# A change to a kernel

A Trainium2 kernel in raw Bass. Each change is traced through the code before it is run; then its result is given, and at the end why.

## The inputs

From the reference program:

~~~python
D_MODEL = 1024
BATCH = 1
SEQ = 512
DEPTH = 2
DEC_BATCH = 8
DEC_SEQ = 1
PAST_LEN = 4096
PAGE_SIZE = 128
D_MIX = 2 * D_MODEL
CONV_WIDTH = 4
CHUNK = 64
NORM_EPS = 1e-6
SSD_WIDTH = D_MIX // 2
SSD_HEAD_DIM = 64
SSD_HEADS = SSD_WIDTH // SSD_HEAD_DIM
SSD_GROUPS = 2
SSD_HPG = SSD_HEADS // SSD_GROUPS
SSD_STATE = 128
SSD_CONV_DIM = SSD_WIDTH + 2 * SSD_GROUPS * SSD_STATE
RET_WIDTH = D_MIX // 4
RET_HEADS = 4
RET_HEAD_DIM = RET_WIDTH // RET_HEADS
ROPE_BASE = 10000.0
LRU_WIDTH = D_MIX // 4
LRU_BLOCKS = 8
LRU_BLOCK_DIM = LRU_WIDTH // LRU_BLOCKS
LRU_C = 8.0
IN_WIDTH = SSD_WIDTH + SSD_CONV_DIM + SSD_HEADS + 4 * RET_WIDTH + 2 * LRU_WIDTH
PEER_KEYS = 128
PEER_EXPERTS = PEER_KEYS * PEER_KEYS
PEER_HEADS = 8
PEER_TOPK = 16
PEER_QUERY_DIM = 256
PEER_HALF = PEER_QUERY_DIM // 2
PEER_TOKEN_BLOCK = 256
kernel_name = 'hymba_ssd_retnet_rglru_peer_step'
~~~

The reference program's inputs, by name, type and shape:

~~~text
x_prompt: float32 [1, 512, 1024]
x_sample: float32 [8, 1, 1024]
state_ssd: float32 [2, 8, 16, 128, 64]
state_ssd_conv: float32 [2, 8, 3, 1536]
state_ret: float32 [2, 8, 4, 128, 128]
state_lru: float32 [2, 8, 512]
state_lru_conv: float32 [2, 8, 3, 512]
norm1_w: float32 [2, 1024]
w_in: float32 [2, 1024, 5648]
ssd_conv_w: float32 [2, 4, 1536]
ssd_conv_b: float32 [2, 1536]
ssd_dt_bias: float32 [2, 16]
ssd_a_log: float32 [2, 16]
ssd_d: float32 [2, 16]
ssd_norm_w: float32 [2, 1024]
lru_conv_w: float32 [2, 4, 512]
lru_conv_b: float32 [2, 512]
lru_wa: float32 [2, 8, 64, 64]
lru_ba: float32 [2, 512]
lru_wi: float32 [2, 8, 64, 64]
lru_bi: float32 [2, 512]
lru_lambda: float32 [2, 512]
w_out: float32 [2, 2048, 1024]
norm2_w: float32 [2, 1024]
peer_wq: float32 [2, 1024, 2048]
peer_keys: float32 [2, 8, 2, 128, 128]
peer_u: float32 [2, 16384, 1024]
peer_v: float32 [2, 16384, 1024]
final_norm_w: float32 [1024]
~~~

## The kernel

This version passes the check below. Parts that the changes do not touch are left out, as marked.

~~~python
from contextlib import ExitStack
import numpy as np
import concourse.bass as bass
from concourse import mybir
F32 = mybir.dt.float32
U32 = mybir.dt.uint32
ACT = mybir.ActivationFunctionType
ALU = mybir.AluOpType
AX = mybir.AxisListType
DEPTH, D, SEQ, NS = 2, 1024, 512, 8
T = SEQ + NS
HALF = T // 2
PAST = 4096
EPS = 1e-6
KT = D // 128
H_SSD, P_SSD, N_SSD = 16, 64, 128
H_RET, D_RET = 4, 128
KEYS, H_PEER, TOPK = 128, 8, 16
HC = 2 * H_PEER
SLOTS = H_PEER * TOPK
CH = 128
NCH = SEQ // CH
XBC, XR, KV, Q, Z, G, GATE = 0, 12, 16, 24, 28, 36, 40
NT = 44
Y_SSD, Y_RET, MIX = 16, 24, 28
UNITS = NT + 16 + 16
RING = 4
TILES_L = 1 + NT + 8 + 16
TT = T // 5
NBLK = T // TT
UBUF = 6
VBUF = 10
GRP = 2
NG = SLOTS // GRP
EXPERTS = KEYS * KEYS
ND = 4
STEPS = 73
EXP_AT = 76
ROWS_AT = 32
C_N1, C_N2, C_CW, C_CB, C_D, C_NW, C_BA, C_BI, C_LAM, NCOL = 0, 8, 16, 80, 96, 104, 112, 116, 120, 124
K_COS, K_SIN, K_PERM, K_ID, K_MASK, K_DM, K_GAM, K_TE, K_IOTA, K_ONE, K_FW, NCST = np.cumsum(
    [0, T, T, 128, 128, 128, 4 * CH, 4 * CH, 4, 128, 128, 8]).tolist()
CHEAD = 16
GAMMA_CH = [float((1.0 - 2.0 ** (-5 - h)) ** CH) for h in range(H_RET)]
GAMMA = [float(1.0 - 2.0 ** (-5 - h)) for h in range(H_RET)]
SCALE = D_RET ** -0.5
def decoder_step(nc, x, w, wdt, keys, u_tab, v_tab, cols, heads, cbuf, h0, wblk, s_ssd, s_ret, cst,
                 y, o_ssd_p, o_ret_p, o_tail, o_cbuf, o_lru, o_ssd_s, o_ret_s):
    with ExitStack() as ctx:
        def sb(name, shape):
            return ctx.enter_context(nc.sbuf_tensor(name, shape, F32))
        def sem(name):
            return ctx.enter_context(nc.semaphore(name))
        xT = sb("xT", [128, KT, T])
        hT = sb("hT", [128, KT, T])
        ring = sb("ring", [128, RING, 8, 128])
        C = sb("C", [128, NCST])
        mask = ctx.enter_context(nc.sbuf_tensor("mask", [128, 2, 128], mybir.dt.bfloat16))
# ... lines 59 to 68 left out
        c8 = sb("c8", [128, 6, 4])
        nA = sb("nA", [H_SSD, 1])
        PN = NT * T
        AN = PN + 11360
        AR = sb("AR", [128, AN])
        P = AR[:, 0:PN].rearrange("p (i t) -> p i t", t=T)
        top = [PN]
        def take(shape):
            n = int(np.prod(shape))
            ap = AR[:, top[0]:top[0] + n]
            top[0] += n
            assert top[0] <= AN, (top[0], AN)
            if len(shape) == 2:
                ap = ap.rearrange("p (a b) -> p a b", b=shape[1])
            if len(shape) == 3:
                ap = ap.rearrange("p (a b c) -> p a b c", b=shape[1], c=shape[2])
            return ap
# ... lines 86 to 98 left out
        S = take((H_SSD, P_SSD))
        Sr = take((H_RET, D_RET))
        top[0] = PN
# ... lines 102 to 106 left out
        top[0] = PN
        RW = H_SSD * P_SSD + H_SSD + H_RET * D_RET
# ... lines 109 to 111 left out
        sr_s_t = [take((H_RET, D_RET)) for _ in range(RING)]
        ab_s = take((H_SSD,))
        sdt = take((H_SSD,))
        rows_kept = take((4, T))
        R_CUM, R_NCUM, R_DT, R_TE = range(4)
        def row(i):
            return (rows_kept[0:H_SSD, i, :] if i < 4 else rows_tmp[0:H_SSD, i - 4, :])
        top[0] = PN + T
        rr, la, lt = (take((4, T)) for _ in range(3))
        top[0] = 0
# ... lines 122 to 132 left out
        pick = take((2, SLOTS))
# ... lines 134 to 140 left out
        dots = take((SLOTS,))
        act_d = take((SLOTS,))
        cf = take((SLOTS,))
        u_buf = [take((D,)) for _ in range(UBUF)]
        v_buf = [take((D,)) for _ in range(VBUF - RING)]
        v_buf += [ring[:, i, :, :].rearrange("p b c -> p (b c)") for i in range(RING)]
        PS = ctx.enter_context(nc.psum_tensor("PS", [128, 8, 512], F32))
        ident, ones = C[:, K_ID:K_ID + 128], C[:, K_ONE:K_ONE + 128]
        iota = C[:, K_IOTA:K_IOTA + 128]
        def halves(bank):
            return PS[:, bank:bank + 2, 0:HALF]
        def two(ap):
            return ap.rearrange("p (h t) -> p h t", h=2)
        def hs(i):
            return slice(i * HALF, (i + 1) * HALF)
# ... lines 156 to 160 left out
        raw, dt_raw = sem("raw"), sem("dt_raw")
        conv, act_x, mixin = sem("conv"), sem("act_x"), sem("mixin")
        rot_p, rot_x = sem("rot_p"), sem("rot_x")
# ... lines 164 to 168 left out
        ck_seg, ck_exp, ck_m = sem("ck_seg"), sem("ck_exp"), sem("ck_m")
        ck_y, ck_yr, ck_ye = sem("ck_y"), sem("ck_yr"), sem("ck_ye")
        ck_st, ck_S, st_p = sem("ck_st"), sem("ck_S"), sem("st_p")
        s_t, s_tk = sem("s_t"), sem("s_tk")
        s_rm, s_bc, s_new = sem("s_rm"), sem("s_bc"), sem("s_new")
        s_y, s_ye = sem("s_y"), sem("s_ye")
        ld_s, st_s = ([sem(f"{n}_s{i}") for i in range(RING)] for n in ("ld", "st"))
# ... lines 176 to 179 left out
        states_out, small_out = sem("states_out"), sem("small_out")
# ... lines 181 to 184 left out
        ld_ur = [sem(f"ld_ur{i}") for i in range(UBUF)]
        ld_vr = [sem(f"ld_vr{i}") for i in range(VBUF)]
        e_dot, e_act, e_cf, e_dg, e_mm = (sem(f"e_{n}") for n in ("dot", "act", "cf", "dg", "mm"))
        y_cp, y_tp, m_acc = sem("y_cp"), sem("y_tp"), sem("m_acc")
        st_y = sem("st_y")
        passed = sem("passed")
        v_seq, a_seq = sem("v_seq"), sem("a_seq")
        def apart(eng):
            eng.sem_inc(passed, 1)
        class Order:
            def __init__(self, eng, s):
                self.eng, self.s, self.n, self.settled = eng, s, 0, 0
            def restart(self):
                assert self.settled == self.n
                apart(self.eng)
                self.eng.sem_clear(self.s)
                self.n = self.settled = 0
            def mark(self, ins):
                ins.then_inc(self.s, 1)
                self.n += 1
            def settle(self):
                self.eng.wait_ge(self.s, self.n)
                self.settled = self.n
            def then(self, ins):
                self.mark(ins)
                self.settle()
        block = ctx.enter_context(nc.Block())
        @block.sync
        def _(sp):
            sp.dma_start(xT[:, :, :], x).then_inc(ld_x, 16)
            sp.dma_start(C[:, :], cst).then_inc(ld_x, 16)
            for s, n in ((w_free, RING), (pj_free, 2)):
                sp.sem_inc(s, n)
            for s in (small_out, states_out, ck_seg, ck_S, ck_ye, ck_st, ck_m, s_new, s_ye, s_bc, act_x, rot_x, *st_s):
                sp.sem_inc(s, 1)
            for l in range(DEPTH):
                def load_unit(g, s):
                    sp.dma_start(ring[:, s, :, :], w[l, g * RING + s]).then_inc(ld_w[s], 16)
                G_IN, G_OUT, freed, tiles = NT // RING, 4, (NT + 16) * l, l * TILES_L + NT + 1
                if l > 0:
                    sp.wait_ge(e_mm, l * NBLK * SLOTS)
                with sp.Fori(0, G_IN) as g:
                    for s in range(RING):
                        sp.wait_ge(w_free, freed + g * RING + s + 1)
                        load_unit(g, s)
                for g in range(G_OUT + 1):
                    for s in range(RING):
                        if g == 0:
                            sp.wait_ge(w_free, freed + NT + s + 1)
                        elif g % 2:
                            sp.wait_ge(w_half, l * KT + (g // 2) * RING + s + 1)
                        else:
                            sp.wait_ge(pj, tiles + (g // 2 - 1) * RING + s + 1)
                        load_unit(G_IN + g, s)
                with sp.Fori(1, 4) as g:
                    for s in range(RING):
                        sp.wait_ge(w_free, freed + NT + g * RING + s + 1)
                        load_unit(g + G_IN + G_OUT, s)
            sp.wait_ge(n_h, KT * (2 * DEPTH + 1))
            sp.dma_start(y, hT[:, :, :]).then_inc(st_y, 16)
            sp.wait_ge(st_y, 16)
        @block.gpsimd
        def _(pool):
            for l in range(DEPTH):
# ... lines 249 to 251 left out
                for dst, src in ((col[:, :], cols[l]), (head[:, :], heads[l]), (cb[:, :, :, :], cbuf[l]),
                                 (lru0[:, :, :], h0[l]), (blk[:, :, :], wblk[l]), (wd[:, :, :], wdt[l])):
                    pool.dma_start(dst, src).then_inc(ld_small, 16)
                pool.wait_ge(act_x, 16 * l + 16 + 1)
                pool.wait_ge(rot_x, 8 * l + 8 + 1)
                pool.wait_ge(dt_r, l + 1)
                apart(pool)
                with pool.Fori(0, NS // RING) as i:
                    for b in range(RING):
                        pool.wait_ge(st_s[b], 32 * (l * (NS // RING) + i) + 1)
                        apart(pool)
                        pool.dma_start(st_s_t[b], s_ssd[l, i * RING + b]).then_inc(ld_s[b], 16)
                        pool.dma_start(sr_s_t[b], s_ret[l, i * RING + b]).then_inc(ld_s[b], 16)
                pool.wait_ge(ck_0, l + 1)
                apart(pool)
                with pool.Fori(0, NCH) as c:
                    pool.wait_ge(ck_seg, 4 * (l * NCH + c) + 1)
                    rows = hT[0:H_SSD, 0:4, 0:SEQ].rearrange("p i (c j) -> p i c j", j=CH)
                    pool.tensor_copy(crow[0:H_SSD, :, :], rows[:, :, c, :]).then_inc(ck_r, 1)
                pool.wait_ge(ck_S, 7 * NCH * (l + 1) + 1)
                apart(pool)
                pool.dma_start(o_ssd_p[l], S.rearrange("p a b -> p (a b)")).then_inc(st_p, 16)
                pool.dma_start(o_ret_p[l], Sr.rearrange("p a b -> p (a b)")).then_inc(st_p, 16)
                pool.wait_ge(ck_ye, 2 * NCH * (l + 1) + 1)
                pool.wait_ge(mixin, 16 * (l + 1))
                pool.tensor_tensor(P[:, G:G + 4, :], P[:, Y_RET:Y_RET + 4, :], P[:, G:G + 4, :], ALU.mult).then_inc(yn_g, 1)
# ... lines 278 to 283 left out
                pool.dma_start(o_lru[l], lruo[:, :, :]).then_inc(st_small, 16)
                pool.wait_ge(x_mid, KT * l + KT)
                apart(pool)
                pool.dma_start(kT, keys[l]).then_inc(ld_keys, 16)
                pool.wait_ge(st_small, 48 * l + 48)
                pool.sem_inc(small_out, 1)
                for t in range(NBLK):
                    n = l * NBLK + t
                    pool.wait_ge(q_idx, n + 1)
                    for s in range(SLOTS):
                        g = n * SLOTS + s
                        row_at = bass.IndirectOffsetOnAxis(idx[t % 2][0:TT, s:s + 1], 0)
                        if g >= UBUF:
                            pool.wait_ge(e_dot, g - UBUF + 1)
                        pool.indirect_dma_start(u_buf[g % UBUF][0:TT], None, u_tab, row_at).then_inc(ld_ur[g % UBUF], 16)
                        if g >= VBUF:
                            pool.wait_ge(e_mm, g - VBUF + 1)
                        if s < RING:
                            pool.wait_ge(w_free, (l + 1) * (NT + 16) + RING)
                        pool.indirect_dma_start(v_buf[g % VBUF][0:TT], None, v_tab, row_at).then_inc(ld_vr[g % VBUF], 16)
            pool.wait_ge(st_p, 32 * DEPTH)
            pool.wait_ge(st_small, 48 * DEPTH)
        @block.tensor
        def _(pe):
            mm = pe.matmul
            def sums(src, bank, done, base):
                for k in range(KT):
                    pe.wait_ge(done, base + k + 1)
                    for h in range(2):
                        last = mm(PS[:, bank + h, 0:HALF], ones, src[:, k, hs(h)], start=(k == 0), stop=(k == KT - 1))
                return last
            def unit(l, g, s, b, k0, k1, src, first=True, final=True, normed=None):
                pe.wait_ge(ld_w[s], (l * (UNITS // RING) + g) * 16 + 16)
                for h in range(2):
                    for k in range(8):
                        if normed is not None and h == 0:
                            pe.wait_ge(n_h, normed + k + 1)
                        last = mm(PS[:, 2 * b + h, 0:HALF], ring[:, s, k, :], src[:, k0 + k, hs(h)],
                                  start=(first and k == 0), stop=(final and k == 7), skip_group_check=True)
                return last
            pe.wait_ge(ld_x, 32)
            for l in range(DEPTH):
                tile0 = l * TILES_L
                sums(hT, 0, n_sq, 2 * l * KT).then_inc(n_ss, 1)
                pe.wait_ge(ld_small, 96 * l + 96)
                pe.wait_ge(pj_free, tile0 + 1)
                for h in range(2):
                    for k in range(KT):
                        if h == 0:
                            pe.wait_ge(n_h, 2 * l * KT + k + 1)
                        last = mm(PS[0:H_SSD, 6 + h, 0:HALF], wd[:, k, :], hT[:, k, hs(h)], start=(k == 0), stop=(k == KT - 1))
                last.then_inc(pj, 1)
                def project(g, s):
                    pe.wait_ge(pj_free, tile0 + g * RING + s + 2)
                    unit(l, g, s, s % 2, 0, 8, hT).then_inc(pj, 1)
                with pe.Fori(0, 7) as g:
                    for s in range(RING):
                        project(g, s)
                for i in range(4):
                    project(7, i)
                    pe.wait_ge(raw, 28 * l + 28)
                    for j, t0 in enumerate((KV, Q)):
                        pe.wait_ge(rot_x, l * 8 + i * 2 + 1)
                        for h in range(2):
                            last = mm(PS[:, 4 + 2 * j + h, 0:HALF], C[:, K_PERM:K_PERM + 128],
                                      P[:, t0 + i, hs(h)], start=True, stop=True)
                        last.then_inc(rot_p, 1)
                pe.wait_ge(act_x, 16 * l + 16 + 1)
                pe.wait_ge(rot_x, 8 * l + 8 + 1)
                pe.wait_ge(dt_r, l + 1)
                for i in range(8):
# ... lines 355 to 427 left out
                    def outputs(q):
                        pe.wait_ge(ck_m, 12 * it + 3 * q + 3 + 1)
                        if q == 0:
                            pe.wait_ge(ck_tok, 4 * it + 3)
                        for r in range(4):
                            h = 4 * q + r
                            p0 = 64 * (h % 2)
                            o = PS[p0:p0 + 64, h // 8, (h // 2 % 4) * CH:(h // 2 % 4 + 1) * CH]
                            mm(o, vdt[:, h, :], dec[:, q % 2, r, :], start=True, stop=False, skip_group_check=True)
                            last = mm(o, S[:, h, :], ec[:, q % 2, r, :], start=False, stop=True, skip_group_check=True)
                        last.then_inc(ck_y, 1)
# ... lines 439 to 492 left out
                def scores(t):
                    n = l * NBLK + t
                    pe.wait_ge(q_sc, n)
                    for j in range(HC):
                        last = mm(PS[0:TT, 4 + j // 4, (j % 4) * KEYS:(j % 4 + 1) * KEYS], qT[:, j, t * TT:(t + 1) * TT], kT[:, j, :],
                                  start=True, stop=True)
                    last.then_inc(q_s, 1)
                def token_rows(t):
                    n = l * NBLK + t
                    if n > 0:
                        pe.wait_ge(x_cp, n)
                    if n > 1:
                        pe.wait_ge(m_acc, 2 * (n - 1))
                    for k in range(KT):
                        last = pe.transpose(PS[0:TT, 2 + k // 4, (k % 4) * 128:(k % 4 + 1) * 128], hT[:, k, t * TT:(t + 1) * TT], ident)
                    last.then_inc(x_tp, 1)
                def feature_rows(t):
                    n = l * NBLK + t
                    pe.wait_ge(y_cp, n + 1)
                    if t < NBLK - 1:
                        pe.wait_ge(x_cp, n + 2)
                    for k in range(KT):
                        last = pe.transpose(PS[:, 2 + k // 4, (k % 4) * TT:(k % 4 + 1) * TT], y_tok[0:TT, k * 128:(k + 1) * 128], C[0:TT, K_ID:K_ID + TT])
                    last.then_inc(y_tp, 1)
# ... lines 517 to 539 left out
        def _(act):
            A = act.activation
            own = Order(act, a_seq)
            def norm(m, ready, base, step):
                for k in range(KT):
                    if base + k * step > 0:
                        act.wait_ge(ready, base + k * step)
                    A(hT[:, k, :], xT[:, k, :], ACT.Square).then_inc(n_sq, 1)
                act.wait_ge(n_ss, m + 1)
                A(two(rs), halves(0), ACT.Sqrt, bias=eps[:, 0:1], scale=1.0 / D).then_inc(n_rt, 1)
            act.wait_ge(ld_x, 32)
            act.wait_ge(dt_q, 1)
            for l in range(DEPTH):
# ... lines 553 to 555 left out
                act.wait_ge(pj, tile0 + 1)
                A(two(dtr[0:H_SSD, :]), PS[0:H_SSD, 6:8, 0:HALF], ACT.Copy).then_inc(dt_raw, 1)
                def take_tile(g, s, func, done):
                    act.wait_ge(pj, tile0 + g * RING + s + 2)
                    own.then(A(two(P[:, g * RING + s, :]), halves(2 * (s % 2)), func))
                    act.sem_inc(pj_free, 1)
                    act.sem_inc(w_free, 1)
                    act.sem_inc(done, 1)
                def activate(g, s, func):
                    act.wait_ge(conv, 16 * l + g * RING + s + 1)
                    A(P[:, g * RING + s, :], cv[:, s % 2, :], func).then_inc(act_x, 1)
                def group_loop(a, b, func, done, post=None, post_func=None):
                    with act.Fori(a, b) as g:
                        own.restart()
                        for s in range(RING):
                            take_tile(g, s, func, done)
                            if post is not None:
                                activate(g - post, s, post_func)
                act.sem_inc(pj_free, 1)
                group_loop(0, 1, ACT.Copy, raw)
# ... lines 576 to 580 left out
                act.wait_ge(dt_q, 2 * l + 3)
                A(row(R_TE)[:, 0:SEQ], row(R_TE)[:, 0:SEQ], ACT.Exp).then_inc(dt_e, 1)
                A(row(R_CUM)[:, SEQ:T], row(4)[:, SEQ:T], ACT.Exp).then_inc(dt_e, 1)
                group_loop(2, 5, ACT.Copy, raw, 2, ACT.Silu)
                group_loop(5, 6, ACT.Copy, raw, 2, ACT.Copy)
                group_loop(6, 7, ACT.Copy, raw)
                group_loop(7, 8, ACT.Silu, mixin)
                with act.Fori(0, NS // RING) as i:
                    own.restart()
                    for s in range(RING):
                        n = l * NS + i * RING + s
                        take_tile(i + 8, s, ACT.Silu, mixin)
                        act.wait_ge(s_y, n + 1)
                        A(P[:, Y_SSD:Y_SSD + 12, bass.ds(i * RING + s + SEQ, 1)], PS[:, 7, H_SSD:H_SSD + 12].unsqueeze(2), ACT.Copy).then_inc(s_ye, 1)
                        act.dma_start(o_ssd_s[l, i * RING + s], st_s_t[s].rearrange("p a b -> p (a b)")).then_inc(st_s[s], 16)
                        act.dma_start(o_ret_s[l, i * RING + s], sr_s_t[s].rearrange("p a b -> p (a b)")).then_inc(st_s[s], 16)
                group_loop(10, 11, ACT.Gelu, mixin)
                act.wait_ge(act_x, 16 * l + 16 + 1)
                apart(act)
                act.wait_ge(rot_x, 8 * l + 8 + 1)
                apart(act)
                with act.Fori(0, NCH) as c:
# ... lines 603 to 668 left out
                def take_scores(t):
                    n = l * NBLK + t
                    act.wait_ge(q_s, n + 1)
                    A(s_sb[0:TT, :, :].rearrange("p a b -> p (a b)"), PS[0:TT, 4:8, :].rearrange("p a b -> p (a b)"), ACT.Copy).then_inc(q_sc, 1)
                def take_tokens(t):
                    n = l * NBLK + t
                    act.wait_ge(x_tp, n + 1)
                    A(hx[t % 2][0:TT, :], PS[0:TT, 2:4, :].rearrange("p a b -> p (a b)"), ACT.Copy).then_inc(x_cp, 1)
                def take_results(t):
                    n = l * NBLK + t
                    act.wait_ge(e_mm, (n + 1) * SLOTS)
                    A(y_tok[0:TT, :], PS[0:TT, 0:2, :].rearrange("p a b -> p (a b)"), ACT.Copy).then_inc(y_cp, 1)
                def gate_exps(t):
                    n = l * NBLK + t
                    act.wait_ge(q_sm, n + 1)
                    A(gate[t % 2][0:TT, :], gate[t % 2][0:TT, :], ACT.Exp).then_inc(q_ex, 1)
                def gelus(t, i):
                    g = (l * NBLK + t) * NG + i
                    act.wait_ge(e_dot, (g + 1) * GRP)
                    A(act_d[0:TT, i * GRP:(i + 1) * GRP], dots[0:TT, i * GRP:(i + 1) * GRP], ACT.Gelu).then_inc(e_act, 1)
                def diagonals(t, i):
                    g = (l * NBLK + t) * NG + i
                    act.wait_ge(e_cf, g + 1)
                    for r in range(GRP):
                        s = i * GRP + r
                        if g * GRP + r >= ND:
                            act.wait_ge(e_mm, g * GRP + r - ND + 1)
                        A(dg[s % ND][0:TT, :], C[0:TT, K_ID:K_ID + TT], ACT.Copy, scale=cf[0:TT, s:s + 1]).then_inc(e_dg, 1)
                take_scores(0)
                take_tokens(0)
                gate_exps(0)
                for t in range(NBLK):
                    if t < NBLK - 1:
                        take_scores(t + 1)
                    if t > 0:
                        take_results(t - 1)
                    gelus(t, 0)
                    for i in range(1, NG):
                        if i == EXP_AT // GRP and t < NBLK - 1:
                            gate_exps(t + 1)
                        gelus(t, i)
                        diagonals(t, i - 1)
                        if i == ROWS_AT // GRP + 2 and t < NBLK - 1:
                            take_tokens(t + 1)
                    diagonals(t, NG - 1)
                take_results(NBLK - 1)
            norm(2 * DEPTH, m_acc, 2 * NBLK * DEPTH, 0)
            for b in range(RING):
                act.wait_ge(st_s[b], 32 * DEPTH * (NS // RING) + 1)
        @block.vector
        def _(dve):
            own = Order(dve, v_seq)
            ts, tt, stt = dve.tensor_scalar, dve.tensor_tensor, dve.scalar_tensor_tensor
            def norm(m, w_col):
                dve.wait_ge(n_rt, m + 1)
                own.then(dve.reciprocal(rs, rs))
                for k in range(KT):
                    stt(hT[:, k, :], xT[:, k, :], w_col[:, k:k + 1], rs, ALU.mult, ALU.mult).then_inc(n_h, 1)
            def log1p_of(e, s, w, acc):
                own.then(ts(s, e, 2.0, None, ALU.add))
                own.then(dve.reciprocal(s, s))
                own.then(tt(s, e, s, ALU.mult))
                own.then(tt(w, s, s, ALU.mult))
                own.then(ts(acc, w, 1.0 / 17, None, ALU.mult))
                for k in (15, 13, 11, 9, 7, 5, 3):
                    own.then(stt(acc, acc, 1.0 / k, w, ALU.add, ALU.mult))
                own.then(stt(acc, acc, 1.0, s, ALU.add, ALU.mult))
# ... lines 736 to 739 left out
            for l in range(DEPTH):
# ... lines 741 to 795 left out
                own.restart()
                dve.wait_ge(raw, 28 * l + 28)
                apart(dve)
                with dve.Fori(0, 4) as i:
                    own.restart()
                    for j, t0 in enumerate((KV, Q)):
                        X = P[:, t0 + i, :]
                        dve.wait_ge(rot_p, 8 * l + i * 2 + j + 1)
                        own.mark(tt(two(rt[:, j, :]), halves(4 + 2 * j), two(C[:, K_SIN:K_SIN + T]), ALU.mult))
                        own.then(tt(X, X, C[:, K_COS:K_COS + T], ALU.mult))
                        tt(X, X, rt[:, j, :], ALU.add).then_inc(rot_x, 1)
                own.restart()
                dve.wait_ge(s_t, l + 1)
                own.mark(dve.tensor_copy(sdt[0:NS, :], PS[0:NS, 7, 0:H_SSD]))
                own.mark(dve.tensor_copy(tk_s[0:NS, D:D + H_SSD], PS[0:NS, 7, H_SSD:2 * H_SSD]))
                own.then(ts(tk_s[0:NS, D + H_SSD:RW], PS[0:NS, 6, :], SCALE, None, ALU.mult))
                own.then(tt(tk_s[0:NS, 0:D].rearrange("p (h q) -> p h q", q=P_SSD), PS[0:NS, 4:6, :].rearrange("p b (h q) -> p (b h) q", q=P_SSD),
                            sdt[0:NS, :].unsqueeze(2).to_broadcast([NS, H_SSD, P_SSD]), ALU.mult))
                with dve.Fori(0, NS // RING) as i:
                    for b in range(RING):
# ... lines 816 to 818 left out
                        s, r = st_s_t[b], sr_s_t[b]
                        dve.wait_ge(s_bc, n + 1)
                        ts(rm_s[0:NS, :], tk_s[0:NS, :], C[0:NS, bass.ds(i * RING + b + K_ID, 1)], None, ALU.mult).then_inc(s_rm, 1)
                        dve.wait_ge(ld_s[b], 32 * (l * (NS // RING) + i + 1))
                        for h in range(H_RET):
# ... lines 824 to 844 left out
                with dve.Fori(0, NCH) as c:
# ... lines 846 to 848 left out
                    X = PS[:, 0:2, :].rearrange("p b (h q) -> p (b h) q", q=P_SSD)
# ... lines 850 to 913 left out
                with dve.Fori(0, 2) as g:
                    own.restart()
                    for m in range(RING):
                        dve.wait_ge(pj, tile0 + NT + 1 + g * RING + m + 1)
                        X = two(xT[:, g * RING + m, :])
# ... lines 919 to 924 left out
                R = slice(0, TT)
                grid = [TT, H_PEER, TOPK, TOPK]
                pair = s_top[R].rearrange("p (h c) j -> p h c j", c=2)
                def top_part(vals, rows, out, ids, part):
                    half, what = (0, 0, 0, 1, 1)[part], ("max", "find", "drop", "max", "find")[part]
                    o = slice(8 * half, 8 * half + 8)
                    for i in rows:
                        if what == "max":
                            own.mark(dve.max(out[R, i, o], vals[R, i, :]))
                        elif what == "find":
                            own.mark(dve.max_index(ids[R, i, o], out[R, i, o], vals[R, i, :]))
                        else:
                            own.mark(dve.match_replace(vals[R, i, :], out[R, i, o], vals[R, i, :], -3.0e38))
                def select(side):
                    return i_f[R].rearrange("p (h c) j -> p h c j", c=2)[:, :, side, :].unsqueeze(2).to_broadcast(grid)
                def choose(t, step):
                    n = l * NBLK + t
                    own.settle()
                    if step == 0:
                        dve.wait_ge(q_sc, n + 1)
                    if step < 40:
                        top_part(s_sb, range(2 * (step % 8), 2 * (step % 8) + 2), s_top, i_u, step // 8)
                    elif step == 40:
                        own.mark(dve.tensor_copy(i_f[R], i_u[R]))
                        own.mark(tt(cand[R].rearrange("p h (a b) -> p h a b", b=TOPK), pair[:, :, 0, :].unsqueeze(3).to_broadcast(grid),
                                    pair[:, :, 1, :].unsqueeze(2).to_broadcast(grid), ALU.add))
                    elif step < 61:
                        i = (step - 41) % 4
                        top_part(cand, range(2 * i, 2 * i + 2), c_top, sel, (step - 41) // 4)
                    elif step == 61:
                        sel1 = sel[R].rearrange("p h k -> p (h k)")
                        own.mark(ts(j_u[R, 0, :], sel1, 4, None, ALU.logical_shift_right))
                        own.mark(ts(j_u[R, 1, :], sel1, 15, None, ALU.bitwise_and))
                        tt(gate[t % 2][R].rearrange("p (h k) -> p h k", k=TOPK), c_top[R],
                           c_top[R, :, 0:1].to_broadcast([TT, H_PEER, TOPK]), ALU.subtract).then_inc(q_sm, 1)
                    elif step == 62:
                        own.mark(dve.tensor_copy(j_f[R], j_u[R]))
                    elif step < 69:
                        side, what = (step - 63) // 3, (step - 63) % 3
                        oh4 = oh[R].rearrange("p (h k) j -> p h k j", k=TOPK)
                        if what == 0:
                            own.mark(tt(oh[R], C[R, K_IOTA:K_IOTA + TOPK].unsqueeze(1).to_broadcast([TT, SLOTS, TOPK]),
                                        j_f[R, side, :].unsqueeze(2).to_broadcast([TT, SLOTS, TOPK]), ALU.is_equal))
                        elif what == 1:
                            own.mark(tt(oh4, oh4, select(side), ALU.mult))
                        else:
                            own.mark(dve.tensor_reduce(pick[R, side, :].unsqueeze(2), oh[R], AX.X, ALU.add))
                    elif step == 69:
                        own.mark(ts(pick[R, 0, :], pick[R, 0, :], float(KEYS), float(l * EXPERTS), ALU.mult, ALU.add))
                    elif step == 70:
                        tt(idx[t % 2][R, :], pick[R, 0, :], pick[R, 1, :], ALU.add).then_inc(q_idx, 1)
                        dve.wait_ge(q_ex, n + 1)
                        own.mark(dve.tensor_reduce(gsum[R, 0, :].unsqueeze(2), gate[t % 2][R].rearrange("p (h k) -> p h k", k=TOPK), AX.X, ALU.add))
                    elif step == 71:
                        own.mark(dve.reciprocal(gsum[R, 1, :], gsum[R, 0, :]))
                    elif step == 72:
                        g3 = gate[t % 2][R].rearrange("p (h k) -> p h k", k=TOPK)
                        own.mark(tt(g3, g3, gsum[R, 1, :].unsqueeze(2).to_broadcast([TT, H_PEER, TOPK]), ALU.mult))
                def dot(t, s):
                    g = (l * NBLK + t) * SLOTS + s
                    dve.wait_ge(ld_ur[g % UBUF], 16 * (g // UBUF + 1))
                    u = u_buf[g % UBUF][R, :]
                    dve.tensor_tensor_reduce(u, u, hx[t % 2][R, :], 1.0, 0.0, ALU.mult, ALU.add, dots[R, s:s + 1]).then_inc(e_dot, 1)
                def coefficients(t, i):
                    g = (l * NBLK + t) * NG + i
                    dve.wait_ge(e_act, g + 1)
                    o = slice(i * GRP, (i + 1) * GRP)
                    tt(cf[R, o], act_d[R, o], gate[t % 2][R, o], ALU.mult).then_inc(e_cf, 1)
                def add_results(t):
                    n = l * NBLK + t
                    dve.wait_ge(y_tp, n + 1)
                    for i in range(2):
                        X = xT[:, 4 * i:4 * i + 4, t * TT:(t + 1) * TT]
                        tt(X, X, PS[:, 2 + i, 0:4 * TT].rearrange("p (k c) -> p k c", c=TT), ALU.add).then_inc(m_acc, 1)
                for step in range(STEPS):
                    choose(0, step)
                for t in range(NBLK):
                    own.settle()
                    dve.wait_ge(x_cp, l * NBLK + t + 1)
                    for i in range(NG):
                        for r in range(GRP):
                            dot(t, i * GRP + r)
                        if i > 0:
                            coefficients(t, i - 1)
                        if i == 4 and t > 0:
                            add_results(t - 1)
                        for step in range(max(i - 6, 0) * GRP, max(i - 5, 0) * GRP):
                            if t < NBLK - 1 and step < STEPS:
                                choose(t + 1, step)
                    coefficients(t, NG - 1)
                add_results(NBLK - 1)
                dve.wait_ge(m_acc, 2 * NBLK * (l + 1))
            own.restart()
            norm(2 * DEPTH, C[:, K_FW:K_FW + 8])
def kernel(**inputs):
# ... lines 1020 to 1022 left out
    def feat(a):
        return a.reshape(DEPTH, -1, 128).transpose(0, 2, 1)
    stream = np.concatenate([i["x_prompt"][0], i["x_sample"][:, 0]])
    ins = {"x": stream.reshape(T, KT, 128).transpose(2, 1, 0)}
    wi = i["w_in"]
    cut = lambda a, b: wi[:, :, a:b]
    order = [cut(1024, 2560), cut(5136, 5648), cut(3088, 3600), cut(3600, 4112), cut(2576, 3088),
             cut(0, 1024), cut(4112, 4624), cut(4624, 5136)]
# ... lines 1031 to 1033 left out
    ins["w"] = np.concatenate([units(w_main), out_units, units(i["peer_wq"])], axis=1)
    ins["wdt"] = cut(2560, 2576).reshape(DEPTH, 8, 128, 16).transpose(0, 2, 1, 3)
    ins["keys"] = i["peer_keys"].reshape(DEPTH, HC, KEYS, 128).transpose(0, 3, 1, 2)
    ins["u_tab"] = i["peer_u"].reshape(DEPTH * EXPERTS, D)
    ins["v_tab"] = i["peer_v"].reshape(DEPTH * EXPERTS, D)
    convw = np.concatenate([i["ssd_conv_w"], i["lru_conv_w"]], axis=2)
    convb = np.concatenate([i["ssd_conv_b"], i["lru_conv_b"]], axis=1)
    ins["cols"] = np.concatenate([
# ... lines 1042 to 1046 left out
    cbuf = np.concatenate([i["state_ssd_conv"], i["state_lru_conv"]], axis=3)
# ... lines 1048 to 1059 left out
    ang = np.tile((inv[:, None] * pos[None, :]).astype(np.float32), (2, 1)).astype(np.float64)
# ... lines 1061 to 1067 left out
    gam = np.tile(np.concatenate([np.exp((np.arange(CH) + 1) * g) for g in lg])[None], (128, 1))
    te = np.stack([np.exp((CH - 1 - np.arange(CH)) * g) * SCALE for g in lg], axis=1)
    cst = np.concatenate([np.cos(ang), np.sin(ang), perm, np.eye(128), mask, dm, gam, te,
                          np.tile(np.arange(128.0)[None], (128, 1)), np.ones((128, 128))], axis=1).astype(np.float32)
# ... lines 1072 to 1075 left out
    nc = _bacc.Bacc("TRN2", target_bir_lowering=False, num_devices=1)
    ins = {n: np.ascontiguousarray(a, dtype=np.float32) for n, a in ins.items()}
    args = {n: nc.dram_tensor(n, a.shape, F32, kind="ExternalInput").ap() for n, a in ins.items()}
    args |= {n: nc.dram_tensor(n, s, F32, kind="ExternalOutput").ap() for n, s in outs.items()}
    decoder_step(nc, **args)
    r = _run(nc, [ins], core_ids=[0]).results[0]
    y = r["y"].transpose(2, 1, 0).reshape(T, D)
# ... lines 1083 to 1093 left out
~~~

## The check

Each version is built for the chip and then run in the instruction-level simulator with its race detector on. The run must end, and the outputs must be finite and agree with the reference within bounds. A version can fail by a data race, a semaphore race, a deadlock, NaN or inf, wrong values, a read of memory that it has not written, or a refusal by the build. The simulator fills memory that was never written with NaN and refuses most reads of bytes that still belong to an earlier tile.

## Change 1, to the kernel above

~~~diff
--- before.py
+++ after.py
@@ -28,13 +28,16 @@
 TILES_L = 1 + NT + 8 + 16
 TT = T // 5
 NBLK = T // TT
+GRP, NG = 1, KEYS
+NB, BT, EARLY = 1, 1, 1
 UBUF = 6
 VBUF = 10
-GRP = 2
-NG = SLOTS // GRP
+SG = 2
+NSG = SLOTS // SG
 EXPERTS = KEYS * KEYS
 ND = 4
 STEPS = 73
+TURNS = (0, 4, 5, 0), (4, 7, 4, 80)
 EXP_AT = 76
 ROWS_AT = 32
 C_N1, C_N2, C_CW, C_CB, C_D, C_NW, C_BA, C_BI, C_LAM, NCOL = 0, 8, 16, 80, 96, 104, 112, 116, 120, 124
@@ -44,7 +47,7 @@
 GAMMA_CH = [float((1.0 - 2.0 ** (-5 - h)) ** CH) for h in range(H_RET)]
 GAMMA = [float(1.0 - 2.0 ** (-5 - h)) for h in range(H_RET)]
 SCALE = D_RET ** -0.5
-def decoder_step(nc, x, w, wdt, keys, u_tab, v_tab, cols, heads, cbuf, h0, wblk, s_ssd, s_ret, cst,
+def decoder_step(nc, x, w, wdt, keys, u_tab, v_tab, cols, heads, cbuf, h0, wblk, s_ssd, s_ret, cst, gates, early,
                  y, o_ssd_p, o_ret_p, o_tail, o_cbuf, o_lru, o_ssd_s, o_ret_s):
     with ExitStack() as ctx:
         def sb(name, shape):
@@ -69,7 +72,7 @@
         c8 = sb("c8", [128, 6, 4])
         nA = sb("nA", [H_SSD, 1])
         PN = NT * T
-        AN = PN + 11360
+        AN = PN + 11376
         AR = sb("AR", [128, AN])
         P = AR[:, 0:PN].rearrange("p (i t) -> p i t", t=T)
         top = [PN]
@@ -112,7 +115,15 @@
         sr_s_t = [take((H_RET, D_RET)) for _ in range(RING)]
         ab_s = take((H_SSD,))
         sdt = take((H_SSD,))
+        take((16,))
         rows_kept = take((4, T))
+        top[0] = PN + 10 * T
+        r_in = [take((KT, 128)) for _ in range(2)]
+        r_out = [take((D,)) for _ in range(2)]
+        assert top[0] <= PN + 9296
+        u_rows = nc.dram_tensor("u_rows", (DEPTH * EXPERTS, D), F32, kind="Internal").ap()
+        u_tiles = u_rows.rearrange("(n p) d -> n p d", p=128)
+        v_rows = v_tab.rearrange("l i p e d -> (l i p e) d")
         R_CUM, R_NCUM, R_DT, R_TE = range(4)
         def row(i):
             return (rows_kept[0:H_SSD, i, :] if i < 4 else rows_tmp[0:H_SSD, i - 4, :])
@@ -185,6 +196,8 @@
         ld_ur = [sem(f"ld_ur{i}") for i in range(UBUF)]
         ld_vr = [sem(f"ld_vr{i}") for i in range(VBUF)]
         e_dot, e_act, e_cf, e_dg, e_mm = (sem(f"e_{n}") for n in ("dot", "act", "cf", "dg", "mm"))
+        r_ld, r_st = ([sem(f"r_{n}{i}") for i in range(2)] for n in ("ld", "st"))
+        r_tp, r_cp = sem("r_tp"), sem("r_cp")
         y_cp, y_tp, m_acc = sem("y_cp"), sem("y_tp"), sem("m_acc")
         st_y = sem("st_y")
         passed = sem("passed")
@@ -215,7 +228,7 @@
             sp.dma_start(C[:, :], cst).then_inc(ld_x, 16)
             for s, n in ((w_free, RING), (pj_free, 2)):
                 sp.sem_inc(s, n)
-            for s in (small_out, states_out, ck_seg, ck_S, ck_ye, ck_st, ck_m, s_new, s_ye, s_bc, act_x, rot_x, *st_s):
+            for s in (*r_st, small_out, states_out, ck_seg, ck_S, ck_ye, ck_st, ck_m, s_new, s_ye, s_bc, act_x, rot_x, r_cp, r_cp, *st_s):
                 sp.sem_inc(s, 1)
             for l in range(DEPTH):
                 def load_unit(g, s):
@@ -252,6 +265,14 @@
                 for dst, src in ((col[:, :], cols[l]), (head[:, :], heads[l]), (cb[:, :, :, :], cbuf[l]),
                                  (lru0[:, :, :], h0[l]), (blk[:, :, :], wblk[l]), (wd[:, :, :], wdt[l])):
                     pool.dma_start(dst, src).then_inc(ld_small, 16)
+                def load_tile(i, b):
+                    pool.dma_start(r_in[b], u_tab[l, i]).then_inc(r_ld[b], 16)
+                for b in range(2):
+                    load_tile(b, b)
+                with pool.Fori(0, KEYS // 2 - 1) as i:
+                    for b in range(2):
+                        pool.wait_ge(r_tp, l * KEYS + i * 2 + b + 1)
+                        load_tile(i * 2 + b + 2, b)
                 pool.wait_ge(act_x, 16 * l + 16 + 1)
                 pool.wait_ge(rot_x, 8 * l + 8 + 1)
                 pool.wait_ge(dt_r, l + 1)
@@ -287,6 +308,9 @@
                 pool.dma_start(kT, keys[l]).then_inc(ld_keys, 16)
                 pool.wait_ge(st_small, 48 * l + 48)
                 pool.sem_inc(small_out, 1)
+                for b in range(2):
+                    pool.wait_ge(r_st[b], 16 * (KEYS // 2) * (l + 1) + 1)
+                    apart(pool)
                 for t in range(NBLK):
                     n = l * NBLK + t
                     pool.wait_ge(q_idx, n + 1)
@@ -295,12 +319,12 @@
                         row_at = bass.IndirectOffsetOnAxis(idx[t % 2][0:TT, s:s + 1], 0)
                         if g >= UBUF:
                             pool.wait_ge(e_dot, g - UBUF + 1)
-                        pool.indirect_dma_start(u_buf[g % UBUF][0:TT], None, u_tab, row_at).then_inc(ld_ur[g % UBUF], 16)
+                        pool.indirect_dma_start(u_buf[g % UBUF][0:TT], None, u_rows, row_at).then_inc(ld_ur[g % UBUF], 16)
                         if g >= VBUF:
                             pool.wait_ge(e_mm, g - VBUF + 1)
                         if s < RING:
                             pool.wait_ge(w_free, (l + 1) * (NT + 16) + RING)
-                        pool.indirect_dma_start(v_buf[g % VBUF][0:TT], None, v_tab, row_at).then_inc(ld_vr[g % VBUF], 16)
+                        pool.indirect_dma_start(v_buf[g % VBUF][0:TT], None, v_rows, row_at).then_inc(ld_vr[g % VBUF], 16)
             pool.wait_ge(st_p, 32 * DEPTH)
             pool.wait_ge(st_small, 48 * DEPTH)
         @block.tensor
@@ -336,9 +360,21 @@
                 def project(g, s):
                     pe.wait_ge(pj_free, tile0 + g * RING + s + 2)
                     unit(l, g, s, s % 2, 0, 8, hT).then_inc(pj, 1)
-                with pe.Fori(0, 7) as g:
-                    for s in range(RING):
-                        project(g, s)
+                def turn(i, b):
+                    n = l * KEYS + i
+                    pe.wait_ge(r_ld[b], 16 * (l * (KEYS // 2) + 1) + (i - b) * 8)
+                    pe.wait_ge(r_cp, n + 1)
+                    for k in range(KT):
+                        last = pe.transpose(PS[:, 4 + 2 * b + k // 4, (k % 4) * 128:(k % 4 + 1) * 128], r_in[b][:, k, :], ident)
+                    last.then_inc(r_tp, 1)
+                pe.wait_ge(dt_raw, l + 1)
+                for a, z, per, first in TURNS:
+                    with pe.Fori(a, z) as g:
+                        for s in range(RING):
+                            project(g, s)
+                            for r in range(per):
+                                turn((g - a) * (RING * per) + (first + s * per + r), (s * per + r) % 2)
+                pe.wait_ge(r_cp, KEYS * (l + 1) + 2)
                 for i in range(4):
                     project(7, i)
                     pe.wait_ge(raw, 28 * l + 28)
@@ -564,11 +600,22 @@
                 def activate(g, s, func):
                     act.wait_ge(conv, 16 * l + g * RING + s + 1)
                     A(P[:, g * RING + s, :], cv[:, s % 2, :], func).then_inc(act_x, 1)
+                def take_turned(i, b):
+                    n = l * KEYS + i
+                    act.wait_ge(r_tp, n + 1)
+                    act.wait_ge(r_st[b], 16 * l * (KEYS // 2) + (i - b) * 8 + 1)
+                    A(r_out[b], PS[:, 4 + 2 * b:6 + 2 * b, :].rearrange("p a b -> p (a b)"), ACT.Copy).then_inc(r_cp, 1)
+                    act.wait_ge(r_cp, n + 1 + 2)
+                    act.dma_start(u_tiles[n], r_out[b]).then_inc(r_st[b], 16)
                 def group_loop(a, b, func, done, post=None, post_func=None):
                     with act.Fori(a, b) as g:
                         own.restart()
                         for s in range(RING):
                             take_tile(g, s, func, done)
+                            if b <= 7:
+                                first, per = (0, 5) if b <= 4 else (80 - 64, 4)
+                                for r in range(per):
+                                    take_turned(g * (RING * per) + (first + s * per + r), (s * per + r) % 2)
                             if post is not None:
                                 activate(g - post, s, post_func)
                 act.sem_inc(pj_free, 1)
@@ -581,7 +628,8 @@
                 act.wait_ge(dt_q, 2 * l + 3)
                 A(row(R_TE)[:, 0:SEQ], row(R_TE)[:, 0:SEQ], ACT.Exp).then_inc(dt_e, 1)
                 A(row(R_CUM)[:, SEQ:T], row(4)[:, SEQ:T], ACT.Exp).then_inc(dt_e, 1)
-                group_loop(2, 5, ACT.Copy, raw, 2, ACT.Silu)
+                group_loop(2, 4, ACT.Copy, raw, 2, ACT.Silu)
+                group_loop(4, 5, ACT.Copy, raw, 2, ACT.Silu)
                 group_loop(5, 6, ACT.Copy, raw, 2, ACT.Copy)
                 group_loop(6, 7, ACT.Copy, raw)
                 group_loop(7, 8, ACT.Silu, mixin)
@@ -683,16 +731,16 @@
                     act.wait_ge(q_sm, n + 1)
                     A(gate[t % 2][0:TT, :], gate[t % 2][0:TT, :], ACT.Exp).then_inc(q_ex, 1)
                 def gelus(t, i):
-                    g = (l * NBLK + t) * NG + i
-                    act.wait_ge(e_dot, (g + 1) * GRP)
-                    A(act_d[0:TT, i * GRP:(i + 1) * GRP], dots[0:TT, i * GRP:(i + 1) * GRP], ACT.Gelu).then_inc(e_act, 1)
+                    g = (l * NBLK + t) * NSG + i
+                    act.wait_ge(e_dot, (g + 1) * SG)
+                    A(act_d[0:TT, i * SG:(i + 1) * SG], dots[0:TT, i * SG:(i + 1) * SG], ACT.Gelu).then_inc(e_act, 1)
                 def diagonals(t, i):
-                    g = (l * NBLK + t) * NG + i
+                    g = (l * NBLK + t) * NSG + i
                     act.wait_ge(e_cf, g + 1)
-                    for r in range(GRP):
-                        s = i * GRP + r
-                        if g * GRP + r >= ND:
-                            act.wait_ge(e_mm, g * GRP + r - ND + 1)
+                    for r in range(SG):
+                        s = i * SG + r
+                        if g * SG + r >= ND:
+                            act.wait_ge(e_mm, g * SG + r - ND + 1)
                         A(dg[s % ND][0:TT, :], C[0:TT, K_ID:K_ID + TT], ACT.Copy, scale=cf[0:TT, s:s + 1]).then_inc(e_dg, 1)
                 take_scores(0)
                 take_tokens(0)
@@ -703,14 +751,14 @@
                     if t > 0:
                         take_results(t - 1)
                     gelus(t, 0)
-                    for i in range(1, NG):
-                        if i == EXP_AT // GRP and t < NBLK - 1:
+                    for i in range(1, NSG):
+                        if i == EXP_AT // SG and t < NBLK - 1:
                             gate_exps(t + 1)
                         gelus(t, i)
                         diagonals(t, i - 1)
-                        if i == ROWS_AT // GRP + 2 and t < NBLK - 1:
+                        if i == ROWS_AT // SG + 2 and t < NBLK - 1:
                             take_tokens(t + 1)
-                    diagonals(t, NG - 1)
+                    diagonals(t, NSG - 1)
                 take_results(NBLK - 1)
             norm(2 * DEPTH, m_acc, 2 * NBLK * DEPTH, 0)
             for b in range(RING):
@@ -986,9 +1034,9 @@
                     u = u_buf[g % UBUF][R, :]
                     dve.tensor_tensor_reduce(u, u, hx[t % 2][R, :], 1.0, 0.0, ALU.mult, ALU.add, dots[R, s:s + 1]).then_inc(e_dot, 1)
                 def coefficients(t, i):
-                    g = (l * NBLK + t) * NG + i
+                    g = (l * NBLK + t) * NSG + i
                     dve.wait_ge(e_act, g + 1)
-                    o = slice(i * GRP, (i + 1) * GRP)
+                    o = slice(i * SG, (i + 1) * SG)
                     tt(cf[R, o], act_d[R, o], gate[t % 2][R, o], ALU.mult).then_inc(e_cf, 1)
                 def add_results(t):
                     n = l * NBLK + t
@@ -1001,17 +1049,17 @@
                 for t in range(NBLK):
                     own.settle()
                     dve.wait_ge(x_cp, l * NBLK + t + 1)
-                    for i in range(NG):
-                        for r in range(GRP):
-                            dot(t, i * GRP + r)
+                    for i in range(NSG):
+                        for r in range(SG):
+                            dot(t, i * SG + r)
                         if i > 0:
                             coefficients(t, i - 1)
                         if i == 4 and t > 0:
                             add_results(t - 1)
-                        for step in range(max(i - 6, 0) * GRP, max(i - 5, 0) * GRP):
+                        for step in range(max(i - 6, 0) * SG, max(i - 5, 0) * SG):
                             if t < NBLK - 1 and step < STEPS:
                                 choose(t + 1, step)
-                    coefficients(t, NG - 1)
+                    coefficients(t, NSG - 1)
                 add_results(NBLK - 1)
                 dve.wait_ge(m_acc, 2 * NBLK * (l + 1))
             own.restart()
@@ -1034,8 +1082,8 @@
     ins["w"] = np.concatenate([units(w_main), out_units, units(i["peer_wq"])], axis=1)
     ins["wdt"] = cut(2560, 2576).reshape(DEPTH, 8, 128, 16).transpose(0, 2, 1, 3)
     ins["keys"] = i["peer_keys"].reshape(DEPTH, HC, KEYS, 128).transpose(0, 3, 1, 2)
-    ins["u_tab"] = i["peer_u"].reshape(DEPTH * EXPERTS, D)
-    ins["v_tab"] = i["peer_v"].reshape(DEPTH * EXPERTS, D)
+    ins["u_tab"] = i["peer_u"].reshape(DEPTH, NG, GRP * 128, 8, 128).transpose(0, 1, 4, 3, 2)
+    ins["v_tab"] = i["peer_v"].reshape(DEPTH, NG, GRP, 128, D).transpose(0, 1, 3, 2, 4)
     convw = np.concatenate([i["ssd_conv_w"], i["lru_conv_w"]], axis=2)
     convb = np.concatenate([i["ssd_conv_b"], i["lru_conv_b"]], axis=1)
     ins["cols"] = np.concatenate([
@@ -1076,6 +1124,8 @@
     nc = _bacc.Bacc("TRN2", target_bir_lowering=False, num_devices=1)
     ins = {n: np.ascontiguousarray(a, dtype=np.float32) for n, a in ins.items()}
     args = {n: nc.dram_tensor(n, a.shape, F32, kind="ExternalInput").ap() for n, a in ins.items()}
+    args["gates"] = nc.dram_tensor("gates", (NB, 128, KEYS * BT), F32, kind="Internal").ap()
+    args["early"] = nc.dram_tensor("early", (EARLY, 128, GRP * T), F32, kind="Internal").ap()
     args |= {n: nc.dram_tensor(n, s, F32, kind="ExternalOutput").ap() for n, s in outs.items()}
     decoder_step(nc, **args)
     r = _run(nc, [ins], core_ids=[0]).results[0]
~~~

### Trace

1. Hunks in order.
   - Constants: `GRP, NG = 1, KEYS` now shape the tables; `SG`, `NSG` take the old slot-group roles; `TURNS` is new.
   - Signature: `gates` and `early` are added, and no printed line reads them.
   - Arena: `AN` grows by 16; `take((16,))` precedes `rows_kept`; `r_in` and `r_out` start at `PN + 10 * T`; DRAM `u_rows` is new, with view `u_tiles`; `v_rows` is a view of `v_tab`.
   - Semaphores: `r_ld`, `r_st`, `r_tp`, `r_cp`; SP primes each `r_st` with 1 and `r_cp` with 2.
   - Pool: `load_tile` loop; `r_st` waits before the gathers; gathers read `u_rows` and `v_rows`.
   - Tensor: `turn` transposes into banks 4-7; a wait on `dt_raw` before and on `r_cp` after.
   - Scalar: `take_turned` copies to `r_out` and stores; `group_loop(2, 5)` is split.
   - Expert loops: names change to `SG`, `NSG`.
   - Host: `u_tab` becomes feature-major tiles, `v_tab` gets five dims, two internal tensors are added.

2. Turn counts. `(0, 4, 5, 0)`: 4 groups x 4 slots x 5 = 80, numbers 0 to 79. `(4, 7, 4, 80)`: 3 x 4 x 4 = 48, numbers 80 to 127. On ScalarE, for b <= 4 the number is g*20 + s*5 + r. For b of 5 to 7 it is g*16 + 16 + s*4 + r, giving 80 at g = 4 and 127 at g = 6, s = 3, r = 3. Starts are even, so the buffer `(s * per + r) % 2` is the parity of i on both engines. Lines 576 to 580 are left out and presumably hold the g = 1 group.

3. Load handshake. For i = 0, PE waits `r_ld[0]` at 16; for i = 2 at 32; for i = 126 at 16 + 1008 = 1024. Layer 1 starts at 16*65 = 1040. Pool issues tile 2 only after `r_tp` reaches 1, so transposes of tile 0 have finished reading `r_in[0]` and only one load per semaphore is in flight. The 63 trips end with tiles 126 and 127. Could increments of two loads mix in one wait? No: the next load needs `r_tp`, which follows the wait on the previous one.

4. PSUM handshake. `r_cp` begins at 2. Turn n waits n + 1, so turn 0 and turn 1 run free and turn 2 needs one copy, that of turn 0, which frees the same two banks. Turn 127 needs 126 copies. The dt matmul uses banks 6 and 7; `pe.wait_ge(dt_raw, l + 1)` follows its copy out. Projection tiles use banks 0-3. Rotations use banks 4-7, and `pe.wait_ge(r_cp, KEYS * (l + 1) + 2)` covers all 128 copies. No two engines meet in a bank here.

5. Could PE and ScalarE block each other? PE order is project, then its turns; ScalarE order is `take_tile`, then the same turns. Project s+1 waits for `pj_free`, which ScalarE gives in `take_tile` before the turns. Each turn waits for a copy two back. Loads come from Pool, which waits only for `r_tp`. No cycle in the printed lines; part of the dt exchange is not printed.

6. Store handshake. ScalarE waits `r_st[b]` at (i-b)*8 + 1: 1 for i = 0, 17 for i = 2, 1009 for i = 126. So store i-2 is complete before `r_out[b]` is rewritten. `act.wait_ge(r_cp, n + 1 + 2)` puts the copy before its own store. The stores of turns 126 and 127 are waited for by no later turn of the layer. The next waits on `r_st` are layer 1's first turns and Pool's `pool.wait_ge(r_st[b], 16 * (KEYS // 2) * (l + 1) + 1)`, just before the gathers.

7. Layout. T = 520, so `r_in` starts at PN + 5200 and takes 2048 elements, to 7248; `r_out` takes 7248 to 9296, exactly the assertion's limit. Which bytes are these in the step-state layout? `rows_kept` is 2080 elements; the old size 11360 - 2080 = 9280, and the new 16-element pad moves it to 9296. If `rows_kept` ends the arena, as the matching growth of 16 indicates, then `sdt` is 9264 to 9280, `ab_s` 9248 to 9264, and the four `sr_s_t` tiles of 512 fill 7200 to 9248. Forward check: two rows of `RW` = 1552 and four state tiles of 1024 make 7200, the same number (lines 109 to 111 are left out). So `r_out[0]`, 7248 to 8272, lies over most of `sr_s_t[0]`, all of `sr_s_t[1]` and part of `sr_s_t[2]`; `r_out[1]` lies over the rest, `ab_s` and `sdt`.

8. What orders the store's read of `r_out` against the load of `sr_s_t`? Pool's program reaches `pool.dma_start(sr_s_t[b], s_ret[l, i * RING + b])` after waits on `act_x`, `rot_x`, `dt_r` and `st_s[b]`. At l = 0, i = 0 the last waits only for the primed 1. `rot_x` reaching its full count implies rotations, hence `rot_p`, hence PE's wait for all `r_cp`. That proves all copies into `r_out` are done and all reads of `r_in` too. It says nothing of the stores, whose completion `r_st` reports.

9. Does queue order close it? The stores are issued from ScalarE and the state loads from Pool. The Trainium skill's DMA page states that nothing orders DMAs across the engines and that the completion semaphore is the ordering available. The unprojected last tiles put time between them, but time is not an edge. Thus the reads by stores 126 and 127 and the writes of the `sr_s_t` loads have no order. VectorE's write of `sdt` also touches `r_out[1]` with no wait on `r_st`.

10. `r_in` overlaps `st_s_t[2]`, `st_s_t[3]` and the head of `sr_s_t[0]`, and `lt` (4680 to 6760). Those are later than PE's final read by the chain of step 8. At layer 1 the first `load_tile` rests on Pool's waits in lines 249 to 251, left out.

11. Data. `u_tab[l, i]` is [feature in block, block, expert]; transposing [:, k, :] gives experts on partitions and features k*128 on, so `u_tiles[n]` holds rows n*128 on, the original order. With GRP = 1, `v_rows` flattens to the original order. Gathers wait for 1024*(l+1) + 1 on both `r_st`, all stores of the layer. The renaming keeps `SG` = 2 and `NSG` = 64, the former values. The Scalar copy reads two fp32 banks into SBUF, which is legal.

12. Weighing. Counts, banks, values and the DRAM read close. One gap remains: the last two stores out of `r_out` against the state loads over the same SBUF bytes, met in layer 0 before any expert work. A detector that follows orderings should report it; only one that needs actual overlap in time would let it by. The forecast is a data race.

Verdict before the run: it fails with a data race (chance of passing: 23 in 100).

### Result

The version failed with a data race.

~~~text
RaceCondition: Single-core race (core 0)
WRITE(AR) without proper synchronization with prior op READ(AR) that updates r_st0 to 1025, but this WRITE only waited on r_st0 >= 1009. Both are SDMA packets (numbered per (queue, engine) ring, over the whole run, in the order their producers registered them): prior is packets on HWDGE queue of Activation (qActDynamicHW) engines 0,1,2,3,4,5,6,7,8,9,10,11,12,13,14,15 (#126 on engine 0); current is packets on SWDGE queue 0 (qPoolDynamic) engines 0,1,2,3,4,5,6,7,8,9,10,11,12,13,14,15 (#135 on engine 0): different DMA queues, and nothing but a waited semaphore orders packets across queues. Remedy [cut]
Prior Instruction I-21160 : ACT DMACopy wait:S[r_cp]>=129 out=[dt.float32@u_rows_set+16515072:[[1024, 128], [1, 1024]]] in=[dt.float32@AR_set+30128:[[34256, 128], [1, 1024]]] queue=qActDynamicHW mode=Copy oob_is_err=True cce_op=AluOpType.bypass single_packet=False ant_dge_precooked=True  update:S[r_st0]+=16
Current Instruction I-429 :  PL DMACopy out=[dt.float32@AR_set+30080:[[34256, 128], [1, 512]], R64[Pool_bcreg0_lo:Pool_bcreg0_hi]] in=[dt.float32@s_ret_set:R[Pool_tmp_427][[512, 128], [1, 512]], R64[Pool_bcreg0_lo:Pool_bcreg0_hi]] queue=qPoolDynamic mode=Copy oob_is_err=True cce_op=AluOpType.bypass single_packet=False ant_dge_precooked=False  update:S[ld_s0]+=16
~~~

## Trying a fix

Step 8 found this. I-21160 is store 126 from `r_out[0]` (30128 = PN + 7248), taking `r_st0` to 1025; I-429 loads `sr_s_t[0]` (30080 = PN + 7200) knowing only 1009, turn 126's wait. One ScalarE wait before tile group 7 also covers `r_st[1]` and VectorE's `sdt`.

~~~diff
--- before.py
+++ after.py
@@ -633,4 +633,7 @@
                 group_loop(5, 6, ACT.Copy, raw, 2, ACT.Copy)
                 group_loop(6, 7, ACT.Copy, raw)
+                for b in range(2):
+                    act.wait_ge(r_st[b], 16 * (KEYS // 2) * (l + 1) + 1)
+                    apart(act)
                 group_loop(7, 8, ACT.Silu, mixin)
                 with act.Fori(0, NS // RING) as i:
~~~

`project(7, 3)` needs `pj_free` from the take of tile 29, now after 1025 on both `r_st`; the last rotation, Pool's `rot_x` wait and `sdt` follow. The message's 1009 shows that such chained waits are counted. Both totals are reached by stores already issued, so no deadlock is expected, and layer 1 increments come after the wait. The main risk is a hidden fault around `r_in` or the arena in layer 1, where ordering lines are left out. Chance of passing: 77 in 100.

The patched version passed the check.

The run confirms that two waits on ScalarE, one per `r_st`, order the stores before the state loads; it was not run on a chip. The patch cures the fault. `sdt` was never reported; the patched version orders that half through `pj_free` and the rotations. It gives up the overlap of the last stores with ScalarE's tile group 7. Pool's `r_st` waits before the gathers now repeat an order already proven.

## Why change 1 failed

The deciding rule is that only a waited completion semaphore orders DMAs of different queues, as the message and the Trainium skill's DMA page state. Before the change the same state load stood, but `r_out` and its stores did not exist, so these bytes needed no such wait. A chip could therefore store overwritten rows into `u_rows`; not run.

The trace in hindsight. Steps 7 to 9 decided it: the overlap from 7248, the missing store wait, and "nothing orders DMAs across the engines". The message confirms the derived start of `sr_s_t[0]`, which step 7 inferred past left-out lines 109 to 111. Step 8's "It says nothing of the stores" is too strong: the copies themselves come after waits on `r_st`, so the chain proves stores 0 to 125. Step 9 rightly names only 126 and 127.

Step 12's "One gap remains" is too few. Step 9 had already found a second, `sdt` (9264 to 9280) written by VectorE inside `r_out[1]` (8272 to 9296) with no wait on `r_st`. The message does not name that pair, so it is likely rather than shown. The patched version orders it through `pj_free` and the rotations.

Step 10's layer-1 doubt rests on lines 249 to 251, which are left out; the patched version passed without touching that place.

To carry over. When a change lays DMA staging buffers over another phase's tiles, check that each later writer of those bytes, a DMA of another queue or a compute engine, is ordered after the last store's completion; a wait that proves the copy into the buffer does not prove the store out of it.
